# A change to a kernel

A Trainium2 kernel in Tile. Each change is traced through the code before it is run; then its result is given, and at the end why.

## The inputs

From the reference program:

~~~python
D_MODEL = 1024
BATCH = 1
SEQ = 1024
DEPTH = 1
DEC_BATCH = 1
DEC_SEQ = 64
PAST_LEN = 512
CHUNK = 64
Q_BLOCK = 128
SB_HEADS = 8
SB_HEAD_DIM = 64
SB_WIDTH = SB_HEADS * SB_HEAD_DIM
ML_HEADS = 4
ML_HEAD_DIM = 128
ML_WIDTH = ML_HEADS * ML_HEAD_DIM
CONV_W = 4
D_FF = -(-8 * D_MODEL // (3 * 256)) * 256
EPS = 1e-6
IN_SPLITS = (SB_WIDTH, SB_WIDTH, SB_WIDTH,
             2 * ML_WIDTH,
             ML_WIDTH, ML_WIDTH,
             ML_HEADS, ML_HEADS,
             D_MODEL, D_MODEL)
IN_WIDTH = 3 * SB_WIDTH + 4 * ML_WIDTH + 2 * ML_HEADS + 2 * D_MODEL
kernel_name = 'stickbreak_mlstm_parallel_adaln_stream_step'
_drawn_inputs = setup_inputs
def setup_inputs(seed: int = 0) -> dict:
    key = jax.random.key(seed)
    ks = iter(jax.random.split(key, 40))
    f32 = jnp.float32
    def nrm(shape, scale):
        return jax.random.normal(next(ks), shape, f32) * scale
    def gain(shape):
        return 1.0 + nrm(shape, 0.02)
    b_if = jnp.concatenate([nrm((DEPTH, ML_HEADS), 0.1),
                            jnp.linspace(3.0, 6.0, ML_HEADS, dtype=f32)[None, :] + nrm((DEPTH, ML_HEADS), 0.1)], axis=-1)
    return {
        'x_prompt': nrm((BATCH, SEQ, D_MODEL), 1.0),
        'x_sample': nrm((DEC_BATCH, DEC_SEQ, D_MODEL), 1.0),
        'c_prompt': nrm((BATCH, D_MODEL), 1.0),
        'c_sample': nrm((DEC_BATCH, D_MODEL), 1.0),
        'cache_sb_k': nrm((DEPTH, DEC_BATCH, PAST_LEN, SB_HEADS, SB_HEAD_DIM), 1.0),
        'cache_sb_v': nrm((DEPTH, DEC_BATCH, PAST_LEN, SB_HEADS, SB_HEAD_DIM), 1.0),
        'state_mlstm_C': nrm((DEPTH, DEC_BATCH, ML_HEADS, ML_HEAD_DIM, ML_HEAD_DIM), 0.3),
        'state_mlstm_n': nrm((DEPTH, DEC_BATCH, ML_HEADS, ML_HEAD_DIM), 0.3),
        'state_mlstm_m': nrm((DEPTH, DEC_BATCH, ML_HEADS), 1.0),
        'state_conv': nrm((DEPTH, DEC_BATCH, CONV_W - 1, 2 * ML_WIDTH), 1.0),
        'norm1_g': gain((DEPTH, D_MODEL)),
        'norm2_g': gain((DEPTH, D_MODEL)),
        'w_ada': nrm((DEPTH, D_MODEL, 6 * D_MODEL), 0.5 * D_MODEL ** -0.5),
        'b_ada': nrm((DEPTH, 6 * D_MODEL), 0.02),
        'w_in': nrm((DEPTH, D_MODEL, IN_WIDTH), D_MODEL ** -0.5),
        'b_if': b_if,
        'w_conv': nrm((DEPTH, CONV_W, 2 * ML_WIDTH), CONV_W ** -0.5),
        'b_conv': nrm((DEPTH, 2 * ML_WIDTH), 0.02),
        'ml_norm_g': gain((DEPTH, ML_WIDTH)),
        'w_a': nrm((DEPTH, SB_WIDTH, D_MODEL), SB_WIDTH ** -0.5),
        'w_b': nrm((DEPTH, ML_WIDTH, D_MODEL), ML_WIDTH ** -0.5),
        'w_out': nrm((DEPTH, D_MODEL, D_MODEL), D_MODEL ** -0.5),
        'w_ff_gate': nrm((DEPTH, D_MODEL, D_FF), D_MODEL ** -0.5),
        'w_ff_up': nrm((DEPTH, D_MODEL, D_FF), D_MODEL ** -0.5),
        'w_ff_down': nrm((DEPTH, D_FF, D_MODEL), D_FF ** -0.5),
        'final_g': gain((D_MODEL,)),
    }
def setup_inputs(seed=0):
    import zlib
    import numpy as np
    out = dict(_drawn_inputs(seed))
    spreads = {}
    factors = {'cache_sb_k': 6.349,
     'cache_sb_v': 3.602,
     'norm2_g': 8.0,
     'ml_norm_g': 27.449,
     'final_g': 7.764}
    for name, (base, spread) in spreads.items():
        noise = np.random.default_rng([zlib.crc32(name.encode()), seed]).standard_normal(out[name].shape)
        drawn = base * np.exp(spread * noise) if base else spread * noise
        out[name] = __import__('jax').numpy.asarray(drawn.astype(out[name].dtype))
    for name, factor in factors.items():
        out[name] = (out[name] * factor).astype(out[name].dtype)
    return out
~~~

## The kernel

This version passes the check below. Parts that the changes do not touch are left out, as marked.

~~~python
from contextlib import ExitStack
import concourse.bass as bass
import concourse.tile as tile
from concourse import mybir
from concourse.masks import make_identity
from concourse._compat import with_exitstack
F32 = mybir.dt.float32
F32R = mybir.dt.float32r
AF = mybir.ActivationFunctionType
ALU = mybir.AluOpType
AX = mybir.AxisListType
P = 128
NS = 64
NP = 1024
T = NS + NP
D = 1024
KB = 8
# ... lines 18 to 21 left out
FFB = 22
NF = 10
HT = T // 2
QT = T // 4
XW = 3 + NS + 3 + NP
CW = XW - 3
SIZES = dict(xn=T, xt=D, xj=D, x=XW, acc=CW, sg=9 * P, vf=T, vx=9 * 129, og=T, W=9 * P, hn=9 * 129, nat=9 * P, vst=9 * P,
             qs=T, kh=T, kl=T, vs=8 * P, craw=512, be=1024, re=1025, ya=T)
@with_exitstack
def trunk(ctx, tc, a, o, dbg=None, stop=None):
# ... lines 32 to 34 left out
    wp = ctx.enter_context(tc.tile_pool(name="wp", bufs=3))
    up = ctx.enter_context(tc.tile_pool(name="up", bufs=16, side="right"))
    dram = ctx.enter_context(tc.tile_pool(name="scr", bufs=1, space=bass.MemoryType.DRAM))
# ... lines 38 to 41 left out
    def hi_pool(out, in_):
        nc.gpsimd.tensor_scalar(out, in_, 1.0, 0.0, ALU.mult, ALU.add)
# ... lines 44 to 47 left out
    def w_unit(fills, name):
        raw = wp.tile([P, KB, P], F32, tag="wr", name=f"wr_{name}")
        for dst, src in fills(raw):
            nc.sync.dma_start(dst, src)
# ... lines 52 to 56 left out
    def cols(w, c0, n=P):
        return w[:, c0 : c0 + n].rearrange("(kb p) n -> p kb n", p=P)
    def mm3(ps, wh, wl, xh, xl, first, last):
        nc.tensor.matmul(ps, wh, xh, start=first, stop=False)
        nc.tensor.matmul(ps, wh, xl, start=False, stop=False)
        nc.tensor.matmul(ps, wl, xh, start=False, stop=last)
    def rsqrt_cols(pool, out, v, n, tag):
# ... lines 64 to 68 left out
        nc.vector.tensor_scalar(s, s, -0.5, 1.5, ALU.mult, ALU.add)
# ... lines 70 to 79 left out
    nc.gpsimd.affine_select(out=tri, in_=ones, compare_op=ALU.is_ge, fill=0.0, base=0,
                            pattern=[[1, P]], channel_multiplier=-1)
    amask = const.tile([P, P], F32, name="amask")
    nc.gpsimd.affine_select(out=amask, in_=ones, compare_op=ALU.is_ge, fill=0.0, base=-1,
                            pattern=[[-1, P]], channel_multiplier=1)
    nc.vector.tensor_scalar(amask, amask, -1.0, 1e30, ALU.add, ALU.mult)
# ... lines 86 to 89 left out
    nc.vector.tensor_scalar(mmask, tri, -1.0, 1e30, ALU.add, ALU.mult)
# ... lines 91 to 98 left out
    def rows(ap):
        return ap.rearrange("a (b p) -> (a b) p", p=P)
    def c1col(i):
        return c1T[:, i : i + 1]
    w_conv = lambda j, b: c1col(j * 8 + b)
    b_conv = lambda b: c1col(32 + b)
    n1g = lambda b: c1col(40 + b)
    n2g = lambda b: c1col(48 + b)
    b_ada = lambda i: c1col(80 + i)
    mlg = lambda h: c2T[:, h : 1 + h]
    fgc = lambda m: c2T[:, 8 + m : 9 + m]
    wif_raw = const.tile([P, KB, 8], F32, name="wif_raw")
    wif = const.tile([P, KB, 2, 8], F32R, name="wif")
    bif = const.tile([P, 8], F32, name="bif")
    ya_d = dram.tile([3, P, T], F32, name="ya_d")
    yb_d = dram.tile([4, P, T], F32, name="yb_d")
    ga_d = dram.tile([KB, P, T], F32, name="ga_d")
    gb_d = dram.tile([KB, P, T], F32, name="gb_d")
    pb_d = dram.tile([KB, P, T], F32, name="pb_d")
    nm_d = dram.tile([36, P], F32, name="nm_d")
    KH = D // 2
    NFC = NF * P
    HC = NFC // 2
    wsum_d = {x: dram.tile([KH, 2, HC + 1], F32, name=f"wsum{x}_d") for x in (1, 2, 3, 4)}
    def wpart(w, half, c):
# ... lines 124 to 156 stand in the diff
        n = 1
        for d in shape[1:]:
            n *= d
        t = cur["sb"].tile([P, SIZES[tag]], dtype, tag=tag, name=name, bufs=bufs)
        v = t[: shape[0], :n]
        if len(shape) == 3:
            v = v.rearrange("p (x y) -> p x y", y=shape[2])
        return v
    def bank(tag, name, bufs=2):
        return cur["ps"].tile([P, 512], F32, tag=tag, name=name, bufs=bufs)
    cur = {}
    def open_phase(name):
        st = ExitStack()
        cur["sb"] = st.enter_context(tc.tile_pool(name=f"sb_{name}", bufs=1, reuse_waits="tile"))
        cur["ps"] = st.enter_context(tc.tile_pool(name=f"ps_{name}", bufs=1, space=PSUM, reuse_waits="tile"))
        return st
    px = ExitStack()
    xpool = px.enter_context(tc.tile_pool(name="xpool", bufs=2))
    C_s = xpool.tile([P, 4, 129], F32, tag="C_s", name="C_s", bufs=1)
    p0 = open_phase("start")
    def ada_blocks(blocks, tag, nb, load):
        n = len(blocks)
        i0, step = blocks[0], blocks[-1] - blocks[0]
        ps = bank(tag, f"ps_ada{i0}", nb)
        for b, i in enumerate(blocks):
# ... lines 182 to 191 left out
        dst = mod[:, i0 : i0 + step + 1, :]
        bias = c1T[:, 80 + i0 : 81 + i0 + step]
        if n == 2:
            dst, bias = dst[:, ::step, :], bias[:, ::step]
        nc.vector.tensor_reduce(
            dst, ps[:, 256 : 256 + n * P].rearrange("p (b g c) -> p b c g", b=n, c=32)[:, :, 0:2, :], axis=AX.X, op=ALU.add)
        nc.vector.tensor_add(dst, dst, bias[:, :, None].to_broadcast([P, n, 2]))
    xts = [up.tile([P, T], F32, tag="u", name=f"xt{j}")[: TILES[j][1], 0:D] for j in range(9)]
    uh, ul = [], []
    for k in range(KB):
        uh.append(up.tile([P, T], F32R, tag="u", name=f"uh{k}"))
        ul.append(up.tile([P, T], F32R, tag="u", name=f"ul{k}"))
    def ada_pair(kb):
        ada_blocks((kb, 8 + kb), "s0", 2, lambda i: small([P, KB, P], f"wada{i}", "wa", bufs=10))
        nc.vector.tensor_scalar(A1[:, kb, :], mod[:, 8 + kb, :], 1.0, n1g(kb), ALU.add, ALU.mult)
    warm = small([P, 2], "warm", "warm", bufs=1)
    nc.scalar.activation(warm[:, 0:1], ones[:, 0:1], AF.Sigmoid)
    c0 = small([16, P], "c0", "c0", bufs=1)
    nc.sync.dma_start(c0[0:8, :], rows(a["c_prompt"]))
    nc.sync.dma_start(c0[8:16, :], rows(a["c_sample"]))
    for j in range(9):
        nc.sync.dma_start(xts[j], x_s if j == 0 else x_p[(j - 1) * P : j * P, :])
    c1 = small([P, P], "c1", "c1", bufs=1)
    nc.sync.dma_start(c1[0:32, :], rows(a["w_conv"][0]))
    nc.sync.dma_start(c1[32:40, :], rows(a["b_conv"]))
    nc.sync.dma_start(c1[40:48, :], rows(a["norm1_g"]))
    nc.sync.dma_start(c1[48:56, :], rows(a["norm2_g"]))
    nc.sync.dma_start(c1[56:80, :], rows(a["state_conv"][0, 0]))
    nc.sync.dma_start(c1[80:128, :], rows(a["b_ada"]))
    sg = small([16, P], "c_sig", "c_sig")
    nc.scalar.activation(sg, c0, AF.Sigmoid)
    nc.scalar.activation(warm[0:16, 1:2], sg[:, 0:1], AF.Sqrt)
    nc.vector.tensor_mul(c0, c0, sg)
    psc = bank("s0", "ps_c0")
    nc.tensor.transpose(psc[:, 0:16], c0, ident[0:16, 0:16])
# ... lines 227 to 229 left out
    def norm_x(c):
# ... lines 231 to 233 left out
        for i, j in enumerate(CTILES[c]):
            L = TILES[j][1]
            junk = small([P, D], f"xj{j}", "xj", bufs=1)
            nc.scalar.activation(junk[:L], xts[j], AF.Square, accum_out=ss[:L, i : i + 1])
        v = small([P, 3], f"xv{c}", "xv")
        nc.vector.tensor_scalar(v, ss, 1.0 / D, EPS, ALU.mult, ALU.add)
# ... lines 240 to 242 left out
        for i, j in enumerate(CTILES[c]):
            L = TILES[j][1]
# ... lines 245 to 265 left out
    class Pair:
        pass
    pairs = [Pair() for _ in range(4)]
    heads = [Pair() for _ in range(4)]
    qk_d = dram.tile([4, 2, 2, P, T], F32, name="qk_d")
    v_d = dram.tile([4, 2, P, 9, P], F32, name="v_d")
# ... lines 272 to 288 left out
    def unit(name, fills, evac, alloc=None):
        wh, wl = w_unit(fills, name)
        if alloc:
            alloc()
        for c, (s, e) in enumerate(CHUNKS):
# ... lines 294 to 297 left out
            yield
    def w_cols(c0):
        return lambda raw: [(raw, cols(w_in, c0))]
# ... lines 301 to 303 left out
    def to_natural(srcT, dst, name, nb=2):
        for c in range(3):
# ... lines 306 to 309 left out
            if c == 0:
                nc.scalar.copy(dst[:64, 0, :], ps[:64, 0:P])
                nc.scalar.copy(dst[:, 1:3, :], ps[:, P : 3 * P].rearrange("p (x y) -> p x y", y=P))
            else:
                nc.scalar.copy(dst[:, 3 * c : 3 * c + 3, :], ps[:, : 3 * P].rearrange("p (x y) -> p x y", y=P))
    def store_nat(nat, outp, outs, c0):
        nc.sync.dma_start(outs[:, c0 : c0 + P], nat[:64, 0, :])
        nc.sync.dma_start(outp[:, c0 : c0 + P].rearrange("(c t) d -> t c d", t=P), nat[:, 1:9, :])
    def stick(zps, n, mask, name, scale=0.125):
# ... lines 319 to 324 left out
        for ps, c0, w in reversed(zps):
            nc.scalar.activation(rest[:, c0 : c0 + w], ps, AF.Sigmoid, scale=-scale)
            nc.scalar.activation(beta[:, c0 : c0 + w], ps, AF.Sigmoid, scale=scale)
# ... lines 328 to 338 left out
    def k_post(p):
# ... lines 340 to 342 left out
        yield
    def v_post(p):
# ... lines 345 to 347 left out
        for i in range(2):
            vst = slot([P, 9, P], f"vst{p}_{i}", "vst", 1, F32R)
            for r, c in ((slice(0, 64), slice(0, 1)), (slice(0, P), slice(1, 9))):
# ... lines 351 to 355 left out
        yield
    def load_head(p, i):
        r = slice(64 * i, 64 * i + 64)
# ... lines 359 to 362 left out
        for half in range(2):
            o_ = slice(64 * half, 64 * half + 64)
# ... lines 365 to 369 left out
    def attention(p):
        c0 = p * P
        hd = [load_head(p, i) for i in range(2)]
        vx = small([P, 5, 2, P], f"vx{p}", "vx", F32R, bufs=1)
        def load_cache(src, name):
            craw = slot([P, 512], f"{name}{p}", "craw", 1)
            nc.sync.dma_start(craw.rearrange("p (c d) -> p c d", d=P), src[:, c0 : c0 + P].rearrange("(c t) d -> t c d", t=P))
# ... lines 377 to 383 left out
        def sample():
# ... lines 385 to 408 left out
            yield
# ... lines 410 to 428 left out
            for i in range(2):
                r = slice(64 * i, 64 * i + 64)
# ... lines 431 to 436 left out
            yield
        for i in range(2):
            qs, kh, kl, vs = hd[i]
            for m in range(4):
                avs = []
                for t in (2 * m, 2 * m + 1):
# ... lines 443 to 445 left out
                    for k0 in range(0, n, 512):
                        w = min(512, n - k0)
                        z = bank("z", f"z{p}_{i}_{t}_{k0}")
                        nc.tensor.matmul(z[:, :w], q, kh[:, NS + k0 : NS + k0 + w], start=True, stop=False)
                        nc.tensor.matmul(z[:, :w], q, kl[:, NS + k0 : NS + k0 + w], start=False, stop=True)
                        zps.append((z[:, :w], k0, w))
                    avs.append(stick(zps, n, amask, f"{p}_{i}_{t}"))
                    yield
# ... lines 454 to 473 left out
                qc = slice(NS + 256 * m, NS + 256 * (m + 1))
# ... lines 475 to 477 left out
                if p == 3 and i == 1:
                    qc = slice(0 if m == 0 else NS + 256 * m, NS + 256 * (m + 1))
                    hi_act(yh[3][:, qc], ya[:, qc])
                    lo_dve(yl[3][:, qc], ya[:, qc], yh[3][:, qc])
                yield
            if i == 0:
                yield from sample()
# ... lines 485 to 494 left out
    def gates_if():
        pre = slot([16, T], "ifr", "vf", 2)
        for c, (s, e) in enumerate(CHUNKS):
# ... lines 498 to 502 left out
            yield
        ps = bank("m", "ps_ift")
# ... lines 505 to 511 left out
        for r, c in ((slice(0, 64), slice(0, 1)), (slice(0, P), slice(1, 9))):
# ... lines 513 to 515 left out
            for dst, k in ((icol, 0), (x, 4)):
                nc.vector.tensor_add(dst[r, c], g[r, c, k : k + 4], bif[r, None, k : k + 4].to_broadcast([r.stop, n, 4]))
        yield
        t = small([P, 9, 4], "g_t", "g1", bufs=1)
# ... lines 520 to 530 left out
        for k in (13.0, 11.0, 9.0, 7.0, 5.0, 3.0):
            nc.vector.scalar_tensor_tensor(q, q, 1.0 / k, d, ALU.add, ALU.mult)
        nc.vector.scalar_tensor_tensor(q, q, 1.0, sq, ALU.add, ALU.mult)
        nc.vector.tensor_scalar_min(x, x, 0.0)
        nc.vector.scalar_tensor_tensor(x, q, -2.0, x, ALU.mult, ALU.add)
        nc.vector.memset(x[64:128, 0, :], 0.0)
        yield
        ps = bank("m", "ps_b")
# ... lines 539 to 541 left out
        ps = bank("m", "ps_bl")
# ... lines 543 to 546 left out
        ps = bank("m", "ps_at")
# ... lines 548 to 555 left out
        ps = bank("m", "ps_am")
# ... lines 557 to 565 left out
        for h in range(4):
            nc.vector.tensor_tensor_scan(mn[:, 1:9, h], amr[:, 1:9, h], bl[:, 1:9, h], 0.0, ALU.max, ALU.add)
# ... lines 568 to 570 left out
        ps = bank("m", "ps_mcb")
        nc.tensor.matmul(ps[:, 0:36], ones[0:1, :], fl(mc), start=True, stop=True)
        nc.vector.tensor_copy(fl(mcb), ps[:, 0:36])
        ps = bank("m", "ps_mcc")
# ... lines 575 to 579 left out
        ps = bank("m", "ps_nm")
# ... lines 581 to 585 left out
        yield
# ... lines 587 to 607 left out
    def conv(h, w):
# ... lines 609 to 613 left out
        for j in (1, 2, 3):
            nc.vector.scalar_tensor_tensor(acc, x[:, j : j + CW], w_conv(j, b), acc, ALU.mult, ALU.add)
# ... lines 616 to 627 left out
    def mlstm(h):
        st = heads[h]
        qT, kT = conv(h, 0), conv(h, 1)
        yield
# ... lines 632 to 643 left out
        for c, (_, L) in enumerate(TILES):
# ... lines 645 to 650 left out
        yield
        for c, (_, L) in enumerate(TILES):
# ... lines 653 to 675 left out
            else:
                nc.vector.scalar_tensor_tensor(Cn, C, dc[:, c : c + 1], pn[:, 320:449], ALU.mult, ALU.add)
# ... lines 678 to 687 left out
            yield
# ... lines 689 to 697 left out
        nc.vector.tensor_reduce(mx, sq, axis=AX.X, op=ALU.add)
        nc.vector.tensor_scalar(mx, mx, 1.0 / P, EPS, ALU.mult, ALU.add)
        rsqrt_cols(cur["sb"], rd, mx, 9, "h")
        nc.vector.tensor_mul(hm, hm, rd[:, :, None].to_broadcast([P, 9, P]))
        yield
        yb = slot([P, T], f"yb{h}", "sg", 2)
        for c in range(3):
# ... lines 705 to 707 left out
            for tt in CTILES[c]:
                L = TILES[tt][1]
# ... lines 710 to 713 left out
        yield
    def w_cols(c0):
        return lambda raw: [(raw, cols(w_in, c0))]
    def gate_unit(b, c0, dst, name):
        def fin(ps, s, e):
            t = small([P, 384], f"gt_{name}{b}_{s}", "gt", bufs=cur["gt"])
            nc.scalar.activation(t[:, : e - s], ps[:, : e - s], AF.Sigmoid)
            nc.sync.dma_start(dst[b][:, s:e], t[:, : e - s])
        return unit(f"{name}{b}", w_cols(c0 + b * P), fin)
    def in_unit(name, c0, i, evac, alloc):
        return unit(name, w_cols(c0), lambda ps, s, e: evac(*i, ps, s, e), lambda: alloc(*i))
# ... lines 725 to 733 left out
    def ada_unit(i):
        ada_blocks((i,), "d", cur["d"], lambda i: wp.tile([P, KB, P], F32, tag="wr", name=f"wada{i}"))
        if 32 <= i < 40:
            b = i - 32
            nc.vector.tensor_scalar(A2[:, b, :], mod[:, i, :], 1.0, n2g(b), ALU.add, ALU.mult)
        yield
    def chain(gens):
        for g in gens:
            yield from g
    def run(consumer, dense, nsteps, nd):
        n = 0.0
        done = False
        if nd == 0:
            for _ in consumer:
                pass
            done = True
        for _ in dense:
# ... lines 751 to 754 left out
        for _ in consumer:
            pass
# ... lines 757 to 760 left out
    nc.tensor.transpose(psc[:, 0:P], c1, ident)
# ... lines 762 to 783 left out
    c2 = small([16, P], "c2", "c0", bufs=1)
# ... lines 785 to 796 left out
        ps = bank("t", f"ps_c0{h}", 3)
# ... lines 798 to 800 left out
    for u in [gates_if()] + ml_units(0)[2:]:
        for _ in u:
            pass
    sums = [(x, k, c) for x, k in ((1, 0), (3, 0), (1, 1), (2, 0), (2, 1), (3, 1), (4, 0), (4, 1)) for c in range(2)]
    for h in range(4):
# ... lines 806 to 814 left out
        for i, g in enumerate([q_, k_, kp, v_, vp] + m_):
            dense.append(g)
            if i < len(said) and said[i] and sums:
                dense.append(sum_step(*sums.pop(0), said[i]))
        run(mlstm(h), chain(dense), 14, 23 if h < 3 else 17)
    ps = bank("t", "ps_cvo", 3)
# ... lines 821 to 837 left out
    def y_tiles(b):
        yh[b] = up.tile([P, T], F32R, tag="u", name=f"yh{b}")
        yl[b] = up.tile([P, T], F32R, tag="u", name=f"yl{b}")
    def load_y(bs):
        raw = {}
        for b in bs:
            raw[b] = up.tile([P, T], F32, tag="u", name=f"yr{b}")
# ... lines 845 to 850 left out
    def wide_unit(w, r0, nb, q, name):
        ws = w_unit(lambda raw: [(raw.rearrange("p (k b) n -> p k (b n)", b=2)[:, :nb, :],
                                  w[r0 : r0 + nb * P, q * 256 : (q + 1) * 256].rearrange("(k p) n -> p k n", p=P))], name)
        return [x.rearrange("p (k b) n -> p k b n", b=2) for x in ws]
    def branch_b():
        for m in range(KB):
            if m % 2 == 0:
                wh, wl = wb0 if m == 0 else wide_unit(w_b, 0, 4, m // 2, f"wb{m}")
            for c, (s, e) in enumerate(CHUNKS):
# ... lines 860 to 869 left out
                yield
    gi, ai = 2, 2
    for p, (ng, na) in enumerate(((5, 6), (5, 8), (4, 8))):
        gs, ads = gates[gi : gi + ng], ada_left[ai : ai + na]
        gi, ai = gi + ng, ai + na
        fill = []
        for i in range(na):
            fill += gs[i : i + 1] + ads[i * na // ng : (i + 1) * na // ng]
        run(attention(p), chain(fill), 27, 0)
# ... lines 879 to 888 left out
    npl = ctx.enter_context(tc.tile_pool(name="npl", bufs=2, reuse_waits="tile"))
# ... lines 890 to 894 left out
    mp = m1.enter_context(tc.tile_pool(name="mp", bufs=32, reuse_waits="tile"))
    def mtile(name, dtype=F32R):
        return mp.tile([P, HT], dtype, tag="m", name=name)
# ... lines 898 to 900 left out
    for m in range(KB):
        if m % 2 == 0:
            wh, wl = wide_unit(w_a, 0, 4, m // 2, f"wa{m}")
        for c, (s, e) in enumerate(CHUNKS):
# ... lines 905 to 915 left out
            for lo, hi in ([(s, HT), (HT, e)] if s < HT < e else [(s, e)]):
                h = lo // HT
                src, r = gts[0][:, lo - s : hi - s], slice(lo - HT * h, hi - HT * h)
# ... lines 919 to 921 left out
    x1_d = dram.tile([KB, P, T], F32, name="x1_d")
    x1t = {}
    for h in range(2):
        for jp in range(2):
            for i in range(2):
                x1t[h, jp, i] = up.tile([P, T], F32, tag="u", name=f"x1_{h}_{jp}_{i}").rearrange("p (j t) -> p j t", j=2)
    acc = npl.tile([P, T], F32, tag="acc", name="acc", bufs=1)
    def x1v(m, s, e):
        h = s // HT
        return x1t[h, m % 4 // 2, m // 4][:, m % 2, s - HT * h : e - HT * h]
# ... lines 932 to 935 left out
    def wo_weights(m):
        xs = npl.tile([NS, P], F32, tag="dg", name=f"xs{m}", bufs=3)
        nc.sync.dma_start(xs, x_s[:, m * P : (m + 1) * P])
        xr = up.tile([P, T], F32, tag="u", name=f"xr{m}")[:, : 8 * P].rearrange("p (c d) -> p c d", d=P)
        nc.sync.dma_start(xr, x_p[:, m * P : (m + 1) * P].rearrange("(c t) d -> t c d", t=P))
        return w_unit(lambda raw: [(raw, cols(w_out, m * P))], f"wo{m}"), [xs] + [xr[:, j, :] for j in range(8)]
    def residual(m, c, xr):
# ... lines 943 to 945 left out
        for tt in CTILES[c]:
            L = TILES[tt][1]
            nc.tensor.transpose(pst[:, off : off + L], xr[tt], ident[:L, :L])
            off += L
        for lo, hi in ([(s, HT), (HT, e)] if s < HT < e else [(s, e)]):
            nc.scalar.copy(x1v(m, lo, hi), pst[:, lo - s : hi - s])
    def wo_mm(m, q, ws):
        (wh, wl), h, r = ws, q // 2, slice(QT * (q % 2), QT * (q % 2 + 1))
        ps = dbank(f"ps_wo{m}_{q}")
        for kb in range(KB):
            mm3(ps[:, :QT], wh[:, kb, :], wl[:, kb, :], mh[kb][h][:, r], ml[kb][h][:, r], kb == 0, kb == KB - 1)
        return ps
    def wo_evac(m, q, ps, first, last):
        s, e = QT * q, QT * (q + 1)
        for lo, hi, g in by_group(s, e):
            x = x1v(m, lo, hi)
            nc.vector.scalar_tensor_tensor(x, ps[:, lo - s : hi - s], mod[:, 16 + m, g : g + 1], x, ALU.mult, ALU.add)
        x = x1v(m, s, e)
# ... lines 964 to 966 left out
        sq = npl.tile([P, QT], F32, tag="sq2", name=f"sq{m}_{q}", bufs=4)
# ... lines 968 to 971 left out
    def wo_half(m, h, ws, first, last, after, xr=None):
        ps = []
        if xr:
            ps = [wo_mm(m, 2 * h + i, ws) for i in range(2)]
# ... lines 976 to 978 left out
        for i in range(2):
            sq.append(wo_evac(m, 2 * h + i, ps[i] if xr else wo_mm(m, 2 * h + i, ws), first, last))
            if i == 1:
                nc.sync.dma_start(x1_d[m][:, HT * h : HT * (h + 1)], x1v(m, HT * h, HT * (h + 1)))
            after(i)
        return sq
    def rstd(accs, c, name):
        pss = sbank(f"ps_ss{name}")
        v = npl.tile([P, 3], F32, tag="v2", name=f"v{name}")
# ... lines 988 to 990 left out
        for j, tt in enumerate(CTILES[c]):
            L = TILES[tt][1]
# ... lines 993 to 995 left out
        if c == 0:
            nc.vector.tensor_scalar(v[:64, 0:1], pss[:64, 0:1], 1.0 / D, EPS, ALU.mult, ALU.add)
            nc.vector.tensor_scalar(v[:, 1:3], pss[:, 1:3], 1.0 / D, EPS, ALU.mult, ALU.add)
        else:
            nc.vector.tensor_scalar(v, pss[:, 0:3], 1.0 / D, EPS, ALU.mult, ALU.add)
        r = npl.tile([P, 3], F32, tag="r2", name=f"r{name}", bufs=3)
        rsqrt_cols(npl, r, v, 3, "2")
        return r
    def rstd_rows(h, sq, rr, new_bank):
        pss = new_bank(f"ps_ss{h}")
        nt = -(-QT // P)
        v = npl.tile([P, 2 * nt], F32, tag="v6", name=f"v6{h}", bufs=1)
        nc.vector.memset(v, 1.0)
        cuts = [(i, j, P * j, min(P, QT - P * j)) for i in range(2) for j in range(nt)]
        for i, j, t0, L in cuts:
            xs = [acc[:, QT * (2 * h + i) : QT * (2 * h + i + 1)], sq[i]]
# ... lines 1012 to 1014 left out
        for i in range(2):
            nc.vector.tensor_scalar(v[:, nt * i : nt * i + nt - 1], pss[:, nt * i : nt * i + nt - 1], 1.0 / D, EPS, ALU.mult, ALU.add)
            L = QT - P * (nt - 1)
            j = nt * (i + 1) - 1
            nc.vector.tensor_scalar(v[:L, j : j + 1], pss[:L, j : j + 1], 1.0 / D, EPS, ALU.mult, ALU.add)
        r = npl.tile([P, 2 * nt], F32, tag="r6", name=f"r6{h}", bufs=1)
        rsqrt_cols(npl, r, v, 2 * nt, "6")
        yield
        for i in range(2):
            row = new_bank(f"ps_rr{h}_{i}")[:, :QT]
# ... lines 1025 to 1028 left out
            nc.scalar.copy(rr[:, i, :], row)
        yield
# ... lines 1031 to 1035 left out
    def modulate2(h, jp, r):
        x = [x1t[h, jp, i] for i in range(2)]
        rr = r.rearrange("p i t -> p (i t)")
        for i in range(2):
            nc.vector.tensor_mul(x[i], x[i], rr[:, None, :].to_broadcast([P, 2, HT]))
            for jj in range(2):
                kb = 2 * jp + jj + 4 * i
                for lo, hi, g in (by_group(0, HT) if h == 0 else [(0, HT, 0)]):
                    nc.scalar.activation(x[i][:, jj, lo:hi], x[i][:, jj, lo:hi], AF.Identity,
                                         bias=mod[:, 24 + kb, g : g + 1], scale=A2[:, kb, g : g + 1])
            yield
        b11, b12, b21, b22 = x[0][:, :, :QT], x[0][:, :, QT:], x[1][:, :, :QT], x[1][:, :, QT:]
        split(h, jp, 1, b11)
        nc.vector.tensor_sub(b11, b11, b12)
        yield
        t2 = npl.tile([P, HT], F32, tag="t2", name=f"t2_{h}_{jp}", bufs=1).rearrange("p (j t) -> p j t", j=2)
        nc.vector.tensor_add(t2, b22, b11)
        split(h, jp, 5, b11)
        yield
        nc.vector.tensor_sub(b11, t2, b21)
        split(h, jp, 6, t2)
        yield
        nc.vector.tensor_sub(b12, b22, b12)
        split(h, jp, 7, b12)
        yield
        for p, src in ((2, b21), (3, b22), (4, b11)):
            split(h, jp, p, src)
            yield
    def op_tiles(h, p, wide):
        res = []
        for x in "hl":
            if wide:
                t = up.tile([P, T], F32R, tag="u", name=f"b{p}{x}_{h}").rearrange("p (i j t) -> p i j t", i=2, j=2)
                res.append([t[:, 0], t[:, 1]])
            else:
                res.append([mtile(f"b{p}{x}_{h}_{i}").rearrange("p (j t) -> p j t", j=2) for i in range(2)])
        ops[h, p] = res
    def step(gen):
        next(gen, None)
    order = (1, 6, 5, 7, 2, 3, 4)
    kept = {}
    for m in range(KB):
        kept[m], xr = wo_weights(m)
        sqs = wo_half(m, 0, kept[m], m == 0, m == KB - 1, lambda i: None, xr)
    for p in order:
        op_tiles(0, p, order.index(p) < 4)
    rows2 = [npl.tile([P, HT], F32, tag="rr", name=f"rr{h}", bufs=1).rearrange("p (i t) -> p i t", i=2) for h in range(2)]
    todo = chain([rstd_rows(0, sqs, rows2[0], sbank), modulate2(0, 0, rows2[0]), modulate2(0, 1, rows2[0])])
    def some(i):
        step(todo)
        if i == 1:
            step(todo)
    again = (7, 6, 5, 0, 1, 2, 3, 4)
    for m in again:
        ws = kept[m]
        if m < 5:
            raw = wp.tile([P, KB, P], F32, tag="wr", name=f"wr_wp{m}")
            nc.sync.dma_start(raw, cols(w_out, m * P))
            ws = [wp.tile([P, KB, P], F32R, tag=t, name=f"{t}_wp{m}") for t in ("wh", "wl")]
# ... lines 1095 to 1102 stand in the diff
        op_tiles(1, p, order.index(p) >= 5)
    banks.close()
    gst = ExitStack()
    gp = gst.enter_context(tc.tile_pool(name="gp", bufs=1, reuse_waits="tile"))
    gb = gst.enter_context(tc.tile_pool(name="gb", bufs=8, space=PSUM, reuse_waits="tile"))
    h_d = dram.tile([FFB, P, T], F32, name="h_d")
    tb_d = dram.tile([FP, P, T], F32, name="tb_d")
    tc_d = dram.tile([FP, P, T], F32, name="tc_d")
    def tq(tag, name):
        return gp.tile([P, QT], F32, tag=tag, name=name, bufs=1)
    def load_pair(i):
        def half(w, r):
            return w[r * KH : (r + 1) * KH, i * P : (i + 1) * P].rearrange("(k p) n -> p k n", p=P)
        def summed(x):
            c, o_ = divmod(i * P, HC)
            return wsum_d[x][:, c, o_ : o_ + P].rearrange("(k p) n -> p k n", p=P)
        res = {}
        if i >= NF:
            raws = []
            for w, nm in ((w_g, "g"), (w_u, "u")):
                raw = wp.tile([P, KB, P], F32, tag="wr", name=f"wr_{nm}{i}")
                nc.sync.dma_start(raw, cols(w, i * P))
                raws.append(raw)
            res[1], res[2], res[0], res[4] = raws[0][:, 0:4], raws[0][:, 4:8], raws[1][:, 0:4], raws[1][:, 4:8]
            return res
        src = {1: half(w_g, 0), 6: summed(2), 5: summed(1), 7: summed(3), 2: half(w_g, 1), 3: summed(4), 4: half(w_u, 1)}
        for k in range(4):
            if k < 3:
                raw = wp.tile([P, KB, P], F32, tag="wr", name=f"wr_{k}_{i}")
            else:
                raw = gp.tile([P, 4, P], F32, tag="S1", name=f"wr_{k}_{i}", bufs=1)
# ... lines 1134 to 1137 left out
    S = {}
    def weight_op(i, p, raw):
        def new(tag):
            return gp.tile([P, 4, P], F32, tag=tag, name=f"{tag}_{i}", bufs=1)
        if i < NF or p in (1, 2, 4):
            src = raw[p]
        elif p == 6:
            S[1], S[2] = new("S1"), new("S2")
            nc.gpsimd.tensor_add(S[1], raw[0], raw[4])
            nc.gpsimd.tensor_add(S[2], S[1], raw[1])
            src = S[2]
        elif p == 5:
            src = S[1]
        elif p == 7:
            src = new("S3")
            nc.gpsimd.tensor_add(src, raw[1], raw[0])
        else:
            src = new("S3")
            nc.gpsimd.tensor_add(src, raw[2], S[2])
        k = order.index(p)
        if k < 6:
            w = wp.tile([P, KB, P], F32R, tag="wh" if k < 3 else "wl", name=f"w{p}_{i}")
        else:
            w = npl.tile([P, T], F32R, tag="acc", name=f"w{p}_{i}", bufs=1)[:, : KB * P].rearrange("p (k n) -> p k n", n=P)
        w = w.rearrange("p (x j) n -> p x j n", x=2)
# ... lines 1163 to 1170 stand in the diff
        t = {}
        def evac(p):
            if p == 1:
                t["p1"] = tq("p1", f"p1_{i}_{h}")
                nc.scalar.copy(t["p1"], ba)
            elif p == 6:
                t["u2"] = tq("u2", f"u2_{i}_{h}")
                nc.vector.tensor_sub(t["u2"], t["p1"], bb)
            elif p == 5:
                nc.vector.tensor_add(h1, bc, t["u2"])
            elif p == 7:
                nc.vector.tensor_add(h1, bd, h1)
            elif p == 2:
# ... lines 1184 to 1190 stand in the diff
            else:
# ... lines 1192 to 1199 stand in the diff
                for k, (a, b) in enumerate(((0, oh), (0, ol), (1, oh))):
# ... lines 1201 to 1219 stand in the diff
    def dn_operand(p, k, raw):
        src, r = {1: (h_d[2 * k], 0), 2: (h_d[2 * k + 1], 0), 3: (h_d[2 * k + 1], 1), 5: (tb_d[k], 0),
                  7: (tb_d[k], 1), 4: (tc_d[k], 0), 6: (tc_d[k], 1)}[p]
        raw = raw.rearrange("p (h t) -> p h t", h=2)
        oh, ol = (x.rearrange("p (h t) -> p h t", h=2) for x in
                  (lambda t: (t[:, :HT], t[:, HT:]))(up.tile([P, T], F32R, tag="u", name=f"o{p}_{k}")))
        nc.sync.dma_start(raw, quarters(src)[:, :, r])
        hi_act(oh, raw)
        lo_dve(ol, raw, oh)
        dn[p, k] = oh, ol
    dn_order = {p: list(range(FP)) for p in order}
    dn_order[1] = list(range(NF // 2, FP)) + list(range(NF // 2))
    def early_operands():
        for k in dn_order[1]:
            dn_operand(1, k, mtile(f"hr{k}", F32))
            yield
    jobs = [(i, (0,)) for i in range(NF)] + [(i, (0, 1)) for i in range(NF, FFB)] + [(i, (1,)) for i in range(NF)]
    raw = load_pair(0)
# ... lines 1238 to 1244 stand in the diff
        if k == FFB:
            todo = early_operands()
        def hook(p, last):
            if last and raw:
# ... lines 1249 to 1270 stand in the diff
    fp = ctx.enter_context(tc.tile_pool(name="fp5", bufs=8, reuse_waits="tile"))
    def pbank(mp, name):
        return pd.tile([P, 512], F32, tag="de"[mp], name=name, bufs=4)
    nc.vector.tensor_scalar_mul(mod[:, 44:48, :], mod[:, 44:48, :], -1.0)
    x1 = [fp.tile([P, T], F32, tag="x", name=f"x1f_{m}", bufs=8) for m in range(KB)]
    xq = [quarters(x) for x in x1]
    us = [fp.tile([P, HT], F32, tag="us", name=f"us{m}", bufs=4).rearrange("p (h t) -> p h t", h=2) for m in range(4)]
    acc2 = npl.tile([P, T], F32, tag="acc", name="acc2", bufs=1)
    accq = quarters(acc2)
    last_sq = {}
    def gain(m, g):
        return mod[:, 40 + m, g : g + 1]
    def add_x1(m, h, r, src):
        if h is None:
            nc.vector.scalar_tensor_tensor(xq[m][:, :, r], src, gain(m, 0), xq[m][:, :, r], ALU.mult, ALU.add)
            return
        x = xq[m][:, h, r]
        for lo, hi, g in (by_group(0, QT) if h == r == 0 else [(0, QT, 0)]):
            nc.vector.scalar_tensor_tensor(x[:, lo:hi], src[:, lo:hi], gain(m, g), x[:, lo:hi], ALU.mult, ALU.add)
    def norm_step(m, r, h=None):
        hs = slice(0, 2) if h is None else slice(h, h + 1)
        x, a = xq[m][:, hs, r], accq[:, hs, r]
        if m == 0:
            nc.scalar.activation(a, x, AF.Square)
        else:
            sq = fp.tile([P, HT], F32, tag="sq", name=f"ysq{m}_{r}_{h}", bufs=3).rearrange("p (h t) -> p h t", h=2)[:, hs]
            nc.scalar.activation(sq, x, AF.Square)
            if m == KB - 1 and h == 1:
                last_sq[2] = sq[:, 0]
            else:
# ... lines 1301 to 1306 stand in the diff
            nc.vector.tensor_sub(us[m][:, h], us[m][:, h], ps)
            if h:
                add_x1(m, None, 1, us[m])
                add_x1(m + 4, None, 1, us[m])
                for i in range(2):
                    add_x1(m + 4, i, 0, us[m][:, i])
        else:
            m_, r = {2: (m, 0), 5: (m + 4, 1), 3: (m, 1), 7: (m + 4, 1), 4: (m + 4, 0)}[p]
            add_x1(m_, h, r, ps)
            if p == 4:
                norm_step(m_, r, h)
            elif p != 5 and h:
                norm_step(m_, r)
    def runs(ks):
        res = []
        for k in ks:
            if res and res[-1][-1] == k - 1:
                res[-1].append(k)
            else:
# ... lines 1326 to 1345 stand in the diff
        lo_dve(wl[:, :n], raw[:, :n], wh[:, :n])
        return [x.rearrange("p (k b) n -> p k b n", b=2) for x in (wh, wl)]
    def dn_raw(name):
        return fp.tile([P, HT], F32, tag="hr", name=name, bufs=8)
    banks5 = {}
    def dn_mm(p, mp, mi, h, w, j, k):
# ... lines 1352 to 1358 stand in the diff
        s = QT * q
        pieces = [(0, NS), (NS, P), (NS + P, QT - NS - P)] if q == 0 else [(s, P), (s + P, P), (s + 2 * P, QT - 2 * P)]
        xs = [acc2[:, s : s + QT]] + ([last_sq[q]] if q in last_sq else [])
        pss = pbank(tag, f"ps_ss{q}")
        v = npl.tile([P, 3], F32, tag="v2", name=f"v{q}")
        nc.vector.memset(v, 1.0)
        for j, (t0, L) in enumerate(pieces):
            for i, x in enumerate(xs):
                nc.tensor.matmul(pss[:L, j : j + 1], x[:, t0 - s : t0 - s + L], ones[:, 0:1], start=i == 0, stop=i == len(xs) - 1)
        for j, (t0, L) in enumerate(pieces):
            nc.vector.tensor_scalar(v[:L, j : j + 1], pss[:L, j : j + 1], 1.0 / D, EPS, ALU.mult, ALU.add)
        r = npl.tile([P, 3], F32, tag="r2", name=f"r{q}", bufs=3)
        rsqrt_cols(npl, r, v, 3, "2")
        for j, (t0, L) in enumerate(pieces):
            y = fp.tile([P, D], F32, tag="y", name=f"y{t0}", bufs=3)
            for half in range(2):
                ps = pbank(tag, f"ps_y{t0}_{half}")
                for k in range(4):
                    nc.tensor.transpose(ps[:L, k * P : (k + 1) * P], x1[4 * half + k][:, t0 : t0 + L], ident)
                dst = y[:L, 512 * half : 512 * half + 512]
                if half:
                    nc.scalar.activation(dst, ps[:L, :], AF.Copy, scale=r[:L, j : j + 1])
# ... lines 1381 to 1387 stand in the diff
        coming = [] if p == 4 else [(dn_seq[x + 1], k) for k in dn_order[dn_seq[x + 1]]]
        def prepare(n):
            for p_, k in coming[:n]:
                dn_operand(p_, k, dn_raw(f"hr{p_}_{k}"))
# ... lines 1392 to 1401 stand in the diff
            if p < 4 or p > 4:
                for ks_ in groups:
                    w = dn_weights(p, mp, ks_)
                    for j, k in enumerate(ks_):
                        for mi in range(2):
                            for h in range(2):
                                dn_mm(p, mp, mi, h, w, j, k)
                        if mp:
                            prepare(1)
                for mi in range(2):
                    for h in range(2):
                        evac(p, 2 * mp + mi, h, banks5[mp, mi, h])
            else:
                ws = [dn_weights(p, mp, ks_) for ks_ in groups]
                for h in range(2):
                    for mis in ((0, 1),) if (mp, h) != (1, 1) else ((0,), (1,)):
                        for w, ks_ in zip(ws, groups):
                            for j, k in enumerate(ks_):
                                for mi in mis:
                                    dn_mm(p, mp, mi, h, w, j, k)
                        for mi in mis:
                            evac(p, 2 * mp + mi, h, banks5[mp, mi, h])
                    if mp == 0 and h == 1:
                        finish(1, 0)
                    elif mp and h == 0:
# ... lines 1427 to 1457 left out
~~~

## The check

Each version is built for the chip and then run in the instruction-level simulator with its race detector on. The run must end, and the outputs must be finite and agree with the reference within bounds. A version can fail by a data race, a semaphore race, a deadlock, NaN or inf, wrong values, a read of memory that it has not written, or a refusal by the build. The simulator fills memory that was never written with NaN and refuses most reads of bytes that still belong to an earlier tile. Tile gives a tile its slot at its first write; tiles of one tag take their slots in the order in which the code first writes them, while other ready work may be reordered; a deadlock over slots is found when the kernel is built.

## Change 1, to the kernel above

~~~diff
--- before.py
+++ after.py
@@ -124,33 +124,18 @@
         return w[half * KH : (half + 1) * KH, c * HC : (c + 1) * HC + 1]
     sum_parts = {1: ((w_u, 0), (w_u, 1)), 2: ((w_g, 0), 1), 3: ((w_u, 0), (w_g, 0)), 4: ((w_g, 1), 2)}
     def sum_step(x, k, c, when):
+        nc.sync.dma_start(wsum_d[x][0:1, c, HC : HC + 1], when())
         src = sum_parts[x][k]
         src = wsum_d[src][:, c, :] if isinstance(src, int) else wpart(*src, c)
-        tied_sum(wsum_d[x][:, c, :], wsum_d[x][0:1, c, HC : HC + 1], src, k, when())
+        if k:
+            nc.gpsimd.dma_start(wsum_d[x][:, c, :], src, accum_op=ALU.add)
+        else:
+            nc.gpsimd.dma_start(wsum_d[x][:, c, :], src)
         return
         yield
-    def tied_sum(dst, edge, src, add, when):
-        nc.sync.dma_start(edge, when)
-        if add:
-            nc.gpsimd.dma_start(dst, src, accum_op=ALU.add)
-        else:
-            nc.gpsimd.dma_start(dst, src)
     FP = FFB // 2
     w4 = w_d.rearrange("(k two p) n -> two k p n", two=2, p=P)
-    dsum_d = {x: dram.tile([FP, P, 2, 257], F32, name=f"dsum{x}_d") for x in (1, 2, 3, 4)}
-    dsum_parts = {1: ((0, 512), (1, 512)), 2: ((0, 0), 1), 3: ((0, 0), (0, 512)), 4: ((1, 0), 2)}
-    dsum_todo = [(x, k, c) for x in (1, 2, 3, 4) for k in range(2) for c in range(2)]
-    def dsum_step(when):
-        if dsum_todo:
-            x, k, c = dsum_todo.pop(0)
-            src = dsum_parts[x][k]
-            if isinstance(src, int):
-                src = dsum_d[src][:, :, c, :]
-            else:
-                c0 = src[1] + 255 * c
-                src = w4[src[0], :, :, c0 : c0 + 257]
-            e = 0 if c else 256
-            tied_sum(dsum_d[x][:, :, c, :], dsum_d[x][0, 0:1, c, e : e + 1], src, k, when)
+    dsum_d = {p: dram.tile([2, 3, P, D], F32, name=f"dsum{p}_d") for p in (5, 6)}
     def small(shape, name, tag, dtype=F32, bufs=2, pool=None):
         return (pool or cur["sb"]).tile(shape, dtype, tag=tag, name=name, bufs=bufs)
     def slot(shape, name, tag, bufs=1, dtype=F32):
@@ -1095,8 +1080,6 @@
             hi_act(ws[0], raw)
             lo_pool(ws[1], raw, ws[0])
         sqs = wo_half(m, 1, ws, m == again[0], m == again[-1], some)
-        if m in again[1::2]:
-            dsum_step(x1v(m, HT, T)[0:1, 0:1])
     for _ in todo:
         pass
     for p in order:
@@ -1163,8 +1146,8 @@
         hi_act(w[:, 0], src)
         lo_dve(w[:, 1], src, w[:, 0])
         return w
-    def gate_up(i, h, ws, after):
-        hst = gp.tile([P, HT], F32, tag="hst", name=f"hst{i}_{h}", bufs=2)
+    def gate_up(i, h, ws, after, k):
+        hst = product_tile(i, h, k)
         h0, h1 = hst[:, :QT], hst[:, QT:]
         ba, bb, bc, bd = (gb.tile([P, 512], F32, tag="g", name=f"ps_{x}{i}_{h}", bufs=8)[:, :QT] for x in ("ga", "gb", "gc", "gd"))
         bank_of = {1: ba, 2: ba, 6: bb, 5: bc, 3: bc, 7: bd, 4: bd}
@@ -1184,7 +1167,7 @@
                 t["g0"] = tq("g0", f"g0_{i}_{h}")
                 nc.scalar.activation(t["g0"], ba, AF.Silu)
             elif p == 3:
-                t["g1"] = tq("g1", f"g1_{i}_{h}")
+                t["g1"] = tq("p1", f"g1_{i}_{h}")
                 nc.vector.tensor_add(t["g1"], bc, t["u2"])
                 nc.scalar.activation(t["g1"], t["g1"], AF.Silu)
                 nc.vector.scalar_tensor_tensor(h1, h1, -1.0, t["g1"], ALU.mult, ALU.mult)
@@ -1192,8 +1175,6 @@
                 nc.vector.tensor_add(h0, bd, t["u2"])
                 nc.vector.scalar_tensor_tensor(h0, h0, -1.0, t["g0"], ALU.mult, ALU.mult)
                 nc.sync.dma_start(h_d[i][:, HT * h : HT * (h + 1)], hst)
-                if h == 0 and i >= NF:
-                    dsum_step(hst[0:1, 0:1])
         for p in order:
             w, (oh, ol), ps = ws[p], ops[h, p], bank_of[p]
             for j in range(4):
@@ -1201,19 +1182,45 @@
                     nc.tensor.matmul(ps, w[:, a, j, :], b[j // 2][:, j % 2, :], start=p in (1, 6, 5, 7) and j == 0 and k == 0,
                                      stop=j == 3 and k == 2, skip_group_check=True)
             evac(p)
+            if k >= NF and i % 2:
+                pair_sums(i, h, hst, p)
             after(p)
-    def t_job(j, h):
-        r = slice(HT * h, HT * (h + 1))
-        b, c = (npl.tile([P, HT], F32, tag=t, name=f"f{t}{j}_{h}", bufs=1) for t in ("rr", "t2"))
-        nc.sync.dma_start(b, h_d[2 * j][:, r])
-        nc.sync.dma_start(c, h_d[2 * j + 1][:, r])
+    held = {}
+    def product_tile(i, h, k):
+        if k < NF or i % 2:
+            return gp.tile([P, HT], F32, tag="hst", name=f"hst{i}_{h}", bufs=2)
+        held[h] = npl.tile([P, HT], F32, tag="rr" if (i // 2 + h) % 2 else "t2", name=f"hst{i}_{h}", bufs=1)
+        return held[h]
+    def pair_sums(i, h, hst, p):
+        b, r = held[h], slice(HT * h, HT * (h + 1))
+        b0, b1, c0, c1 = b[:, :QT], b[:, QT:], hst[:, :QT], hst[:, QT:]
+        if p == 7:
+            nc.vector.tensor_sub(b0, b0, b1)
+        elif p == 3:
+            nc.vector.tensor_sub(b1, c1, b1)
+            nc.sync.dma_start(tb_d[i // 2][:, r], b)
+            held["t2"] = npl.tile([P, QT], F32, tag="sq2", name=f"T2_{i}_{h}", bufs=4)
+            nc.vector.tensor_add(held["t2"], c1, b0)
+            nc.sync.dma_start(tc_d[i // 2][:, HT * h + QT : HT * (h + 1)], held["t2"])
+        elif p == 4:
+            t4 = npl.tile([P, QT], F32, tag="sq2", name=f"T4_{i}_{h}", bufs=4)
+            nc.vector.tensor_sub(t4, held["t2"], c0)
+            nc.sync.dma_start(tc_d[i // 2][:, HT * h : HT * h + QT], t4)
+    def first_sums():
+        t = up.tile([P, T], F32, tag="u", name="tj")
+        b, c = t[:, :HT], t[:, HT:]
         b0, b1, c0, c1 = b[:, :QT], b[:, QT:], c[:, :QT], c[:, QT:]
-        nc.vector.tensor_sub(b0, b0, b1)
-        nc.vector.tensor_sub(b1, c1, b1)
-        nc.vector.tensor_add(c1, c1, b0)
-        nc.vector.tensor_sub(c0, c1, c0)
-        nc.sync.dma_start(tb_d[j][:, r], b)
-        nc.sync.dma_start(tc_d[j][:, r], c)
+        for j in range(NF // 2):
+            nc.sync.dma_start(b, h_d[2 * j][:, :HT])
+            nc.sync.dma_start(c, h_d[2 * j + 1][:, :HT])
+            yield
+            nc.vector.tensor_sub(b0, b0, b1)
+            nc.vector.tensor_sub(b1, c1, b1)
+            nc.vector.tensor_add(c1, c1, b0)
+            nc.vector.tensor_sub(c0, c1, c0)
+            nc.sync.dma_start(tb_d[j][:, :HT], b)
+            nc.sync.dma_start(tc_d[j][:, :HT], c)
+            yield
     dn = {}
     def quarters(ap):
         return ap.rearrange("p (h r t) -> p h r t", h=2, r=2)
@@ -1238,7 +1245,7 @@
     ws = {p: weight_op(0, p, raw) for p in order}
     def gbank(name):
         return gb.tile([P, 512], F32, tag="g", name=name, bufs=8)
-    sums_todo = [(j, 0) for j in range(NF // 2)]
+    early_sums = first_sums()
     todo = chain([rstd_rows(1, sqs, rows2[1], gbank), modulate2(1, 0, rows2[1]), modulate2(1, 1, rows2[1])])
     for k, (i, halves) in enumerate(jobs):
         nxt, nxt_i = {}, jobs[k + 1][0] if k + 1 < len(jobs) else None
@@ -1249,22 +1256,20 @@
                 nxt[p] = weight_op(nxt_i, p, raw)
             if (k < NF and p in (6, 2)) or (k >= FFB and p == 5) or (k == FFB and p == 6):
                 step(todo)
-            if k >= NF and p == 2 and sums_todo:
-                t_job(*sums_todo.pop(0))
+            if NF <= k < FFB and p == 6:
+                step(early_sums)
         for h in halves:
             if h == halves[-1]:
                 raw = load_pair(nxt_i) if nxt_i is not None else None
-            gate_up(i, h, ws, lambda p: hook(p, h == halves[-1]))
-        if k >= NF and i % 2:
-            sums_todo += [(i // 2, h) for h in halves]
+            gate_up(i, h, ws, lambda p: hook(p, h == halves[-1]), k)
         ws = nxt
         if k == NF - 1:
             for _ in todo:
                 pass
     for _ in todo:
         pass
-    for x in sums_todo:
-        t_job(*x)
+    for _ in early_sums:
+        pass
     gst.close()
     m1.close()
     pd = ctx.enter_context(tc.tile_pool(name="pp5", bufs=4, space=PSUM, reuse_waits="tile"))
@@ -1301,6 +1306,8 @@
                 nc.vector.tensor_add(a, a, sq)
         nc.scalar.activation(x, x, AF.Copy, scale=fgc(m))
     def evac(p, m, h, ps):
+        if p == 5:
+            add_x1(m, h, 1, ps)
         if p == 1:
             nc.scalar.copy(us[m][:, h], ps)
         elif p == 6:
@@ -1326,20 +1333,25 @@
                 res.append([k])
         return res
     def dn_weights(p, mp, ks):
-        def fills(raw):
-            raw, x = raw.rearrange("p (k b) n -> p k (b n)", b=2), 0
+        def fill(raw, two, c0):
+            raw, x, c0 = raw.rearrange("p (k b) n -> p k (b n)", b=2), 0, c0 + 256 * mp
             for ks_ in runs(ks):
                 k0, k1 = ks_[0], ks_[-1] + 1
-                if p in (1, 2, 4):
-                    c0 = 256 * mp + (512 if p == 4 else 0)
-                    src = w4[int(p != 1), k0:k1, :, c0 : c0 + 256]
-                else:
-                    src = dsum_d[{6: 2, 5: 1, 3: 4, 7: 3}[p]][k0:k1, :, mp, mp : mp + 256]
-                yield raw[:, x : x + k1 - k0, :], src.rearrange("k p n -> p k n")
+                nc.sync.dma_start(raw[:, x : x + k1 - k0, :], w4[two, k0:k1, :, c0 : c0 + 256].rearrange("k p n -> p k n"))
                 x += k1 - k0
+        n = 2 * len(ks)
         raw = wp.tile([P, KB, P], F32, tag="wr", name=f"wr_d{p}_{mp}_{ks[0]}")
-        for dst, src in fills(raw):
-            nc.sync.dma_start(dst, src)
+        fill(raw, *{1: (0, 0), 2: (1, 0), 4: (1, 512), 5: (0, 512), 6: (0, 0), 7: (0, 512), 3: (1, 0)}[p])
+        if p not in (1, 2, 4):
+            more = fp.tile([P, D], F32, tag="y", name=f"wr2_d{p}_{mp}_{ks[0]}", bufs=3)
+            if p in (5, 7):
+                fill(more.rearrange("p (k n) -> p k n", n=P), *{5: (1, 512), 7: (0, 0)}[p])
+            else:
+                nc.sync.dma_start(more[:, : P * n], dsum_d[{6: 5, 3: 6}[p]][mp, ks[0] // 4][:, : P * n])
+            flat = raw.rearrange("p k n -> p (k n)")[:, : P * n]
+            nc.vector.tensor_add(flat, flat, more[:, : P * n])
+            if p in (5, 6):
+                nc.gpsimd.dma_start(dsum_d[p][mp, ks[0] // 4][:, : P * n], flat)
         wh, wl = (wp.tile([P, KB, P], F32R, tag=t, name=f"{t}_d{p}_{mp}_{ks[0]}") for t in ("wh", "wl"))
         n = 2 * len(ks)
         hi_act(wh[:, :n], raw[:, :n])
@@ -1352,7 +1364,7 @@
         (wh, wl), (oh, ol), ps = w, dn[p, k], banks5[mp, mi, h]
         ks = dn_order[p]
         for i, (a, b) in enumerate(((wh, oh), (wh, ol), (wl, oh))):
-            nc.tensor.matmul(ps, a[:, j, mi, :], b[:, h], start=p in (1, 6, 5, 7) and k == ks[0] and i == 0,
+            nc.tensor.matmul(ps, a[:, j, mi, :], b[:, h], start=p not in (2, 4) and k == ks[0] and i == 0,
                              stop=k == ks[-1] and i == 2, skip_group_check=True)
     y_p, y_s = o["y_prompt"][0], o["y_sample"][0]
     def finish(q, tag):
@@ -1381,7 +1393,7 @@
                 else:
                     nc.vector.tensor_scalar_mul(dst, ps[:L, :], r[:L, j : j + 1])
             nc.sync.dma_start(y_s if t0 < NS else y_p[t0 - NS : t0 - NS + L, :], y[:L])
-    dn_seq = (1, 2, 6, 5, 3, 7, 4)
+    dn_seq = (1, 2, 5, 6, 3, 7, 4)
     for x, p in enumerate(dn_seq):
         ks = dn_order[p]
         groups = [ks[0:4], ks[4:8], ks[8:]]
@@ -1392,10 +1404,10 @@
             del coming[:n]
         prepare(16 - FP)
         for mp in range(2):
-            if p == 1 and mp:
-                for m in range(KB):
+            if p == 2:
+                for m in (range(2), range(2, KB))[mp]:
                     nc.sync.dma_start(x1[m], x1_d[m])
-            if p in (1, 6, 5, 7):
+            if p not in (2, 4):
                 for h in range(2):
                     for mi in range(2):
                         banks5[mp, mi, h] = pbank(mp, f"ps_d{p}_{mp}_{mi}_{h}")[:, :QT]
~~~

### Trace

1. The diff, in order.
- `sum_step` inlines the edge write and the copy or accumulate on `wsum_d`. `tied_sum`, `dsum_step` and the old `dsum_d` go. The new `dsum_d` is `{5, 6}` of `[2, 3, P, D]`.
- The `dsum_step` calls in the `again` loop and in `evac` p 4 go.
- `gate_up` gains a parameter `k`, and `hst` comes from `product_tile` (tag "hst", or "rr"/"t2").
- `g1` moves to tag "p1".
- After `evac(p)`, `pair_sums` runs under `k >= NF and i % 2`. It replaces `t_job` and uses tag "sq2", `tb_d` and `tc_d`.
- `first_sums` takes one "u" tile and is stepped at p 6.
- Down projection: `evac` for p 5 adds to (m, 1) as well, `dn_weights` sums weights on chip with tag "y", p 3 starts its own bank, `dn_seq` becomes (1,2,5,6,3,7,4), and the x1 loads move to p 2.

2. `sum_step`. The edge DMA goes to `wsum_d[x][0:1, c, HC:HC+1]`, followed by the copy or accumulate on the same tensor, with the same operands as the removed helper. The edge write overlaps the DMA that follows, so Tile tracks it as a write after write. This closes.

3. Does `g1` in slot "p1" destroy a live `p1`? `t["p1"]` is written at p 1 and last read at p 6 by `tensor_sub(t["u2"], t["p1"], bb)`. The order is (1,6,5,7,2,3,4), so p 3 comes after. The next half writes p1 only after `scalar_tensor_tensor(h1, h1, -1.0, t["g1"], ...)`. This closes.

4. `product_tile` slots. At k = 10, i = 10: h 0 gives (5+0)%2 = 1, "rr"; h 1 gives "t2". At i = 12: h 0 gives "t2", h 1 gives "rr". At k = 22, i = 0, h 1: "rr". The last other users of these tags are `rows2[1]` and `t2_1_jp`, whose generator is drained at `k == NF - 1`. Each tag therefore has one live holder at a time, and [P, HT] matches. Closed.

5. `first_sums` in tag "u" (16 slots). At k >= 10 the holders are ops[0] wide, 4 × 2 = 8, and ops[1] wide, 2 × 2 = 4, since x1t[1] is finished. That makes 12, and `tj` makes 13. It takes ten yields; p 6 of both halves steps it twice a job from k = 10, so it ends by k = 15. From k = 22, ops[0] is free: 4 + 11 `o1_k` = 15. No slot cycle. Its data are `tb_d[j][:, :HT]` and `tc_d[j][:, :HT]` for j = 0..4, and h_d[0..9] half 0 was written at k = 0..9. Closed for these.

6. Who writes the rest of `tb_d` and `tc_d`? What remains is j = 5..10 in both halves, and j = 0..4 in columns 544..1087. Only `pair_sums` names those, since `t_job` and `sums_todo` are deleted. Its arithmetic agrees with the old one: b0-b1, c1-b1, c1+b0, then that minus c0, stored to the same columns.

7. Is `pair_sums` reached? The signature is `def gate_up(i, h, ws, after, k)`. The body of the loop over `order` is:
`for j in range(4):`
`for k, (a, b) in enumerate(((0, oh), (0, ol), (1, oh))):`
`nc.tensor.matmul(... stop=j == 3 and k == 2 ...)`
`evac(p)`
`if k >= NF and i % 2:`
The inner loop rebinds the same local name. Python has no block scope, so after the three passes k is 2.

8. Runs by hand. Job 11 (i = 11, h = 0): `product_tile(11, 0, 11)` sees k = 11 and gives "hst". At p = 1 the twelve matmuls run, k ends at 2, and `2 >= 10` is false. At p = 7, 3 and 4 it is again 2. Job 21 (i = 21) and job 31 (i = 9, h = 1) do the same. `pair_sums` is never called in any job. The caller's own k is untouched, so `product_tile` and the hook still behave as intended, and nothing stops the build at this point.

9. Consequence. `dn_operand(5, k, ...)` does `nc.sync.dma_start(raw, quarters(src)[:, :, r])` with src `tb_d[k]`, r = 0 and both halves. For k = 0, columns 544..815 were never written. For k = 5, the whole tile was never written. The same holds for p 7 (`tb_d`, r 1), p 6 (`tc_d`, r 1) and p 4 (`tc_d`, r 0). The first such read is at p = 2, mp = 1, where `prepare(1)` fetches the p 5 operands, or in the `prepare` before it. These DRAM bytes hold NaN fill.

10. Could left-out lines write them? `tb_d` and `tc_d` are created just after `gst`, and the code from there to `dn_operand` is printed apart from `load_pair`'s tail and short hunk neighbours. The job loop is printed in the diff and calls only `gate_up`, `step(early_sums)` and `weight_op`. No other writer appears.

11. Remaining places, briefly. Weights: p 5 is (0,512)+(1,512), p 6 is (0,0)+dsum 5, p 7 is (0,512)+(0,0), p 3 is (1,0)+dsum 6, the same four sums as before. Groups start at ks 0, 4, 8, so `ks[0] // 4` is 0, 1, 2 inside [2,3,...], and widths 1024, 1024, 768 are written and read alike. The "y" tag with 3 slots holds [P, D], as `finish` uses it.

12. Banks: p 3 now takes fresh banks with start, and the P5 share of (m, 1) is added in `evac` at p 5, so P3 + P5 still reaches it before `norm_step(m, 1)` at p 3. By the Trainium skill's PSUM page, a first matmul with the start flag clears the bank's written bits and overwrites, so the freshly started p 3 bank carries nothing over. At p 2, mp 0 adds into x1[0..1], loaded just before; mp 1 adds into x1[2..3]. The first use of x1[4..7] is p 5. These close.

13. Weighing. One fault is certain on every schedule: the shadowed `k` removes all `pair_sums`, so the down projection fetches parts of `tb_d` and `tc_d` that nothing wrote. The forecast is a read of never-written memory. NaN in the output would be the same fault seen later.

Verdict before the run: it reads memory that it has not written, or goes out of bounds (chance of passing: 3 in 100).

### Result

The version produced NaN or inf.

~~~text
NonfiniteError: tb_d_11499 has 34816 nan elements, 50%
~~~

## Trying a fix

Steps 7 to 9 found this. The message's 34816 is 128 * 272, half of the 128 * 544 elements that a p 5 operand fetches, so `tb_d[k]` with k in 0..4 lacks its second half. A repair must keep the job number `k` intact for `pair_sums`.

~~~diff
--- before.py
+++ after.py
@@ -1179,7 +1179,7 @@
             w, (oh, ol), ps = ws[p], ops[h, p], bank_of[p]
             for j in range(4):
-                for k, (a, b) in enumerate(((0, oh), (0, ol), (1, oh))):
-                    nc.tensor.matmul(ps, w[:, a, j, :], b[j // 2][:, j % 2, :], start=p in (1, 6, 5, 7) and j == 0 and k == 0,
-                                     stop=j == 3 and k == 2, skip_group_check=True)
+                for n, (a, b) in enumerate(((0, oh), (0, ol), (1, oh))):
+                    nc.tensor.matmul(ps, w[:, a, j, :], b[j // 2][:, j % 2, :], start=p in (1, 6, 5, 7) and j == 0 and n == 0,
+                                     stop=j == 3 and n == 2, skip_group_check=True)
             evac(p)
             if k >= NF and i % 2:
~~~

With the inner index renamed, `k` stays the job number, so every odd job from 10 on reaches `pair_sums`, and both halves of `tb_d` and `tc_d` get written. The matmul flags are unchanged. The new risk is code that has never run: the "rr", "t2" and "sq2" tiles and the reordered down projection after them. Each slot's last reader precedes the next tile's first write, and the sums match the old ones, so a pass is likely. Chance of passing: 87 in 100.

The patched version passed the check.

The run confirms the cause: with `n` as the inner index, the check passes. The patch cures the fault and adds no order; it gives up nothing of the change. The forecast's "code that has never run" is too wide: `pair_sums` had never run, but `product_tile` already gave "rr" and "t2" tiles in the failing run. The patched version was not run on a chip. The printed code shows no other place to mend.

## Why change 1 failed

The rule is Python's: a `for` target rebinds a parameter of the same name, and the new value outlives the loop. It comes from the language and the printed loop. Before the change `gate_up` had no parameter `k`; the test `k >= NF and i % 2` stood in the job loop, on that loop's own `k`, and queued the `t_job` calls.

A chip would be harmed too (not run): by the code it would use whatever those DRAM bytes held as operands.

The trace in hindsight. The forecast had the right fault: it named the unwritten `tb_d` bytes, and the check reported their NaN fill. The kind of failure differed: the verdict said a read of unwritten memory, and the result was recorded as NaN or inf. Step 7 decided it, with step 8 for the jobs and step 9 for the read.

Step 10 is false where it says the job loop "calls only `gate_up`, `step(early_sums)` and `weight_op`": it also calls `load_pair(nxt_i)` and `step(todo)`, and drains `todo`, which at `k == FFB` becomes `early_operands()`. No printed line of these writes `tb_d` or `tc_d`, and the message shows the unwritten half of a `tb_d` fetch, so the finding stands.

Step 9 left the first read open between two `prepare` calls. `prepare(16 - FP)` is 5 operands, k = 0..4, issued before the `mp` loop, and the 50% fits it. No second fault was named, and the patched version's pass shows none that the check finds.

To carry over. When a change adds a parameter to an existing function, check whether a loop or an assignment inside that function rebinds the same name before a use of the parameter. Here that silently removed the only writer of most of `tb_d` and `tc_d`.
